# A change to a kernel

A Trainium2 kernel in raw Bass. Each change is traced through the code before it is run; then its result is given, and at the end why.

## The inputs

From the reference program:

~~~python
D_MODEL = 1024
BATCH = 1
SEQ = 512
DEPTH = 1
GRID_W = 64
CTX_LEN = 256
MIX_WIDTH = D_MODEL
HG_WIDTH = MIX_WIDTH // 2
HG_HEADS = 4
HG_KDIM = 128
HG_KEYS = HG_HEADS * HG_KDIM
HG_VDIM = HG_WIDTH // HG_HEADS
SC_WIDTH = MIX_WIDTH - HG_WIDTH
CONV_W = 3
CHUNK = 32
N_EXPERTS = 16
EC_CAPACITY = 2
EXPERT_DFF = 2 * D_MODEL
N_MOD = 6
EPS = 1e-6
IN_COLS = 3 * HG_KEYS + 2 * HG_WIDTH + 3 * SC_WIDTH
D_MIX = D_MODEL
HEAD_DIM = 64
RWKV_HEADS = 6
D_RWKV = RWKV_HEADS * HEAD_DIM
DECAY_LORA = 64
AAA_LORA = 64
GATE_LORA = 128
RWKV_LNX_EPS = 64e-5
MOBA_HEADS = 6
D_MOBA = MOBA_HEADS * HEAD_DIM
MOBA_BLOCK = 256
MOBA_TOPK = 3
MOBA_QCHUNK = 32
GMLP_GROUPS = 4
D_GMLP = GMLP_GROUPS * HEAD_DIM
GMLP_CHUNK = 128
D_FF = ((8 * D_MODEL // 3 + 255) // 256) * 256
NORM_EPS = 1e-6
A_COLS = 3 * D_RWKV + DECAY_LORA + AAA_LORA + GATE_LORA
B_COLS = 3 * D_MOBA
C_COLS = 2 * D_GMLP
D_IN = A_COLS + B_COLS + C_COLS
_first_inputs = second_inputs
_narrow_inputs = second_inputs
def setup_inputs(seed=0):
    out = dict(first_inputs(seed))
    for name, value in second_inputs(seed + 1).items():
        if name != "x":
            out[name + "_2"] = value
    for name, value in third_inputs(seed + 2).items():
        if name != "x":
            out[name + "_3"] = value
    return out
def setup_inputs(seed=0):
    import zlib
    import numpy as np
    out = dict(_drawn_inputs(seed))
    spreads = {}
    factors = {}
    for name, (base, spread) in spreads.items():
        noise = np.random.default_rng([zlib.crc32(name.encode()), seed]).standard_normal(out[name].shape)
        drawn = base * np.exp(spread * noise) if base else spread * noise
        out[name] = jnp.asarray(drawn.astype(out[name].dtype))
    for name, factor in factors.items():
        out[name] = (out[name] * factor).astype(out[name].dtype)
    return out
~~~

## The kernel

This version passes the check below. Parts that the changes do not touch are left out, as marked.

~~~python
from contextlib import ExitStack
import numpy as np
import concourse.bass as bass
from concourse import mybir
F32 = mybir.dt.float32
U32 = mybir.dt.uint32
I32 = mybir.dt.int32
ALU = mybir.AluOpType
ACT = mybir.ActivationFunctionType
AX = mybir.AxisListType
P = 128
D = 1024
T = 512
TC = 256
KD = D // P
TT = T // P
# ... lines 17 to 32 left out
RING = 3
EXP_CHUNKS = 3 * D * DFF1 // (P * P * WT)
PRODUCTS = [
# ... lines 36 to 40 left out
    ("win2", 24, 8, 4),
# ... lines 42 to 44 left out
    ("ffin2", 2 * NFF2, 8, 4),
# ... lines 46 to 52 left out
    ("ff1_3", 32, 8, 4),
# ... lines 54 to 88 left out
class Semaphores:
# ... lines 90 to 95 left out
    def next(self, reader, name, step=1):
        self.seen[reader, name] = self.seen.get((reader, name), 0) + step
        return self.seen[reader, name]
def three_blocks(nc, x_in, ctx_in, vec_in, const_in, levels_in, pos_in, w_in, out):
    with ExitStack() as stack:
        S = Semaphores(nc, stack)
        sb = lambda name, shape, dt=F32: stack.enter_context(nc.sbuf_tensor(name, shape, dt))
        ring = sb("ring", [P, RING, WT, P])
        X = sb("X", [P, KD, T])
        H = sb("H", [P, KD, T])
        A = sb("A", [P, ARENA, T])
# ... lines 107 to 148 left out
        def weight_tile(name, n, wide=1):
            g = CHUNK0[name] + n // WT
            if n % WT == 0:
                nc.tensor.wait_ge(S[f"loaded{g % RING}"], 16 * (g // RING + 1))
            v = ring[:, g % RING, n % WT:n % WT + wide, :]
# ... lines 154 to 167 left out
        def products_loop(name, moving, rounds, f0=0, k_tiles=8):
            per = WT // k_tiles
            assert (RING * per) % 4 == 0 and f0 % per == 0
            with nc.tensor.Fori(0, rounds) as i:
                for s in range(RING):
                    g = CHUNK0[name] + f0 // per + s
                    nc.tensor.wait_ge(S[f"loaded{g % RING}"], i * 16 + 16 * (g // RING + 1))
                    for j in range(per):
                        f = f0 + s * per + j
                        b = (BANK0[name] + f) % 4
                        nc.tensor.wait_ge(S[f"drained{b}"], i * (RING * per // 4) + bank_uses(name, f))
                        for k in range(k_tiles):
                            mm = nc.tensor.matmul(PS[:, b, :], ring[:, g % RING, j * k_tiles + k, :], moving(k),
# ... lines 181 to 184 left out
        def first_products(pe, name, raw, sums, norm_at=4):
            base = S.next("pe", "raw", 8) - 8
            banks = [open_bank(name, f) for f in range(4)]
            for k in range(8):
                pe.wait_ge(S["raw"], base + k + 1)
                for f in range(4):
                    mm = nc.tensor.matmul(banks[f], weight_tile(name, 8 * f + k), raw(k), start=k == 0, stop=k == 7)
# ... lines 192 to 195 left out
                if k == norm_at:
                    for n, tile in enumerate(sums):
                        pe.wait_ge(S["sumsq"], S.next("pe", "sumsq"))
                        nc.tensor.matmul(PS[:, 5 + n, :], mean, tile, start=True, stop=True).then_inc(S["mean"], 1)
        def other_products(name, moving, nf):
            rounds = (nf - 4) // (RING * WT // 8)
            f0 = 4 + rounds * (RING * WT // 8)
# ... lines 203 to 210 left out
        for _name, _pairs, _t, _s0, _s1, _pu in (("win2", 10, 32, 40, 44, 48), ("ffin2", 20, 32, 40, 44, 48),
                                                 ("ff1_3", 14, 40, 48, 36, 32)):
            quarter = lambda n: A[:, n:n + 2, :].rearrange("p a t -> p (a t)").rearrange("p (k t) -> p k t", t=TC)
            sums = lambda n: [A[:, n + j, :].rearrange("p (a b) -> p a b", b=P) for j in range(4)]
            part = lambda n: A[:, _pu + n // 2, n % 2 * TC:(n % 2 + 1) * TC]
            FAST[_name] = (at, _pairs, [quarter(_t + 2 * j) for j in range(4)], (sums(_s0), sums(_s1)),
# ... lines 217 to 219 left out
        def pair_weights(name, p):
            g = CHUNK0[name] + 1 + p // 2
            return g, blocks(ring[:, g % RING, 16 * (p % 2):16 * (p % 2) + 16, :].rearrange("q a b -> q a b"))
        def pair_bank(p, n):
            return PS[:, 4 * ((p + 1) % 2) + n, 0:TC]
        def fast_products(pe, name):
            u0, pairs, (T1, T2, T3, T4), S_, _ = FAST[name]
            base_t, base_h = S.next("pe", "tsum", 4) - 4, S.next("pe", "h_ready", 8) - 8
            for p in range(pairs):
                u = u0 + p
                g, (A11, A12, A21, A22) = pair_weights(name, p)
                S1, S2, S3, S4 = S_[p % 2]
                if p % 2 == 0:
                    pe.wait_ge(S[f"loaded{g % RING}"], 16 * (g // RING + 1))
                if p == 0:
                    pe.wait_ge(S["h_ready"], base_h + 4)
                if p == 1:
                    all_drained(pe, name, 4)
                if p >= 2:
                    pe.wait_ge(S["c11"], u - 1)
                def product(n, w, x, more=False):
                    for k in range(4):
                        mm = nc.tensor.matmul(pair_bank(p, n), w[:, k, :], x[:, k, :], start=k == 0 and not more,
                                              stop=k == 3, skip_group_check=more)
                        if n == k == 0 and not more and p % 2 == 0:
                            mm.then_inc(S["chunk_used"], 1)
                    mm.then_inc(S["quarter"], 1)
                product(0, A11, HQ[0][0])
                if p == 0:
                    pe.wait_ge(S["tsum"], base_t + 2)
                pe.wait_ge(S["wsum"], 3 * u + 2)
                product(1, S2, T2)
                if p == 0:
                    pe.wait_ge(S["tsum"], base_t + 3)
                if p >= 2:
                    pe.wait_ge(S["c21"], u - 1)
                product(2, S3, T3)
                if p >= 2:
                    pe.wait_ge(S["c12"], u - 1)
                product(3, S1, T1)
                if p == 0:
                    pe.wait_ge(S["h_ready"], base_h + 8)
                pe.wait_ge(S["p1"], u + 1)
                product(0, A12, HQ[1][0], True)
                pe.wait_ge(S["wsum"], 3 * u + 3)
                pe.wait_ge(S["c22"], u + 1)
                product(3, S4, HQ[1][1], True)
                if p == 0:
                    pe.wait_ge(S["tsum"], base_t + 4)
                product(2, A22, T4, True)
        def fast_inputs_dve(dve, name):
            T1, T2, T3, T4 = FAST[name][2]
            tt = nc.vector.tensor_tensor
            base = S.next("dve", "tsum", 4) - 4
            dve.wait_ge(S["h_ready"], S.next("dve", "h_ready", 0))
            tt(T1, HQ[0][1], HQ[0][0], ALU.subtract).then_inc(S["tsum"], 1)
            dve.wait_ge(S["tsum"], base + 1)
            tt(T2, HQ[1][1], T1, ALU.subtract).then_inc(S["tsum"], 1)
# ... lines 278 to 301 stand in the diff
            u = u0 + p
            act.wait_ge(S["quarter"], 7 * u + 1)
            nc.scalar.activation(p1, pair_bank(p, 0), ACT.Copy).then_inc(S["p1"], 1)
            act.wait_ge(S["quarter"], 7 * u + 5)
            nc.scalar.activation(dst[:, 0:TC], pair_bank(p, 0), func).then_inc(S["c11"], 1)
        def fast_out_dve(dve, name, p, one, two):
            u0, _, _, _, (p1, u2, u3) = FAST[name]
            u = u0 + p
            tt = nc.vector.tensor_tensor
            if u:
                dve.wait_ge(S["c21"], u)
# ... lines 313 to 326 stand in the diff
            tt(two[:, 0:TC], pair_bank(p, 2), u2, ALU.add).then_inc(S["c21"], 1)
        def fast_end(name):
            return FAST[name][0] + FAST[name][1]
        def link(eng, engine, ins):
            ins.then_inc(S[f"{engine}_step"], 1)
            eng.wait_ge(S[f"{engine}_step"], S.next(engine, f"{engine}_step"))
        def norm_squares(act, src, sq, n):
            for k in range(n):
                nc.scalar.activation(sq(k), src(k), ACT.Square).then_inc(S["squared"], 1)
        def norm_sum(pe, sq, n, bank, stat=None):
            for k in range(n):
                pe.wait_ge(S["squared"], S.next("pe", "squared"))
                mm = nc.tensor.matmul(bank, ones if stat is None else stat, sq(k), start=k == 0, stop=k == n - 1)
            mm.then_inc(S["summed"], 1)
        def norm_power(act, bank, r, width, eps_col=None, scale=None):
            act.wait_ge(S["summed"], S.next("act", "summed"))
            link(act, "act", nc.scalar.activation(r, bank, ACT.Ln, bias=eps if eps_col is None else eps_col,
                                                  scale=1.0 / width))
            nc.scalar.activation(r, r, ACT.Exp, scale=-0.5).then_inc(S["rstd"], 1)
        a = lambda n: A[:, n, :]
        Q, GB, ZF, I1, G1, GC, V1 = 0, 4, 8, 16, 20, 24, 28
        CZ = A[:, 32:38, :].rearrange("p a t -> p (a t)")
        HC = A[:, 38:42, :].rearrange("p a t -> p (a t)").rearrange("p (k t) -> p k t", t=TC)
        CX = A[:, 42:46, :].rearrange("p a t -> p (a t)").rearrange("p (k t) -> p k t", t=TC)
        MROW = lambda n: A[:, n // 2, (n % 2) * 2 * P:(n % 2 + 1) * 2 * P]
        RX, RC = a(46), A[:, 47, 0:TC]
        WIN1 = [(f, w) for f in ORDER1 for w in ((0, 1) if 4 <= f < 16 else (0,))]
        on_act = lambda f: f < 12 or 16 <= f < 20
        dest1 = lambda f: f + 4 if 4 <= f < 20 else f - 16 if 20 <= f < 24 else f
        CST = a(39), a(40)
        cstate = lambda h, d: CST[d][:, h * P:(h + 1) * P]
        CF = A[:, 24:28, :].rearrange("p a t -> p (a t)")
        CL = A[:, 28:32, :].rearrange("p a t -> p (a t)")
        CKEY = CZ[:, 0:8 * TC]
        CVAL = CZ[:, 8 * TC:12 * TC]
        def first_sync(sp):
            sp.dma_start(vec[:, :], vec_in).then_inc(S["inputs"], 16)
            sp.dma_start(con[:, :], const_in).then_inc(S["inputs"], 16)
            sp.dma_start(X[:, :, :], x_in).then_inc(S["inputs"], 16)
            sp.dma_start(CX, ctx_in).then_inc(S["inputs"], 16)
            for g in range(RING):
                sp.dma_start(ring[:, g, :, :], w_in[g].rearrange("p (a b) -> p a b", b=P)).then_inc(S[f"loaded{g}"], 16)
            def refill(g, begun):
                sp.wait_ge(S["chunk_used"], begun)
                sp.dma_start(ring[:, g % RING, :, :], w_in[g].rearrange("p (a b) -> p a b", b=P)
                             ).then_inc(S[f"loaded{g % RING}"], 16)
            def refill_loop(first, rounds, begun):
                with sp.Fori(0, rounds) as i:
                    for s in range(RING):
                        slot = (first + s) % RING
                        sp.wait_ge(S["chunk_used"], i * RING + (begun + s))
                        sp.dma_start(ring[:, slot, :, :], w_in[i * RING + (first + s)].rearrange("p (a b) -> p a b", b=P)
                                     ).then_inc(S[f"loaded{slot}"], 16)
            before = EXP_END // RING
            refill_loop(RING, before, 2)
            for g in range((before + 1) * RING, EXP_END + RING):
                refill(g, g - RING + 2)
            after = (NCHUNKS - EXP_END - RING) // RING
            refill_loop(EXP_END + RING, after, EXP_END + 3)
            for g in range(EXP_END + RING + after * RING, NCHUNKS):
                refill(g, g - RING + 3)
# ... lines 388 to 609 left out
        def running_sums_dve(dve, u):
# ... lines 611 to 616 left out
            if u % 2 == 0:
                nc.vector.tensor_copy(CU, PR)
                link(dve, "dve", nc.vector.tensor_tensor(r(RE), tot, r(PR), ALU.subtract))
            else:
                link(dve, "dve", nc.vector.tensor_tensor(RE, PR, LF, ALU.subtract))
                link(dve, "dve", nc.vector.tensor_tensor(r(CU), tot, r(RE), ALU.subtract))
# ... lines 623 to 721 left out
        def experts_tensor(pe):
            pe.sem_inc(S["hid_turned"], 4)
            g0 = CHUNK0["experts"]
            with pe.Fori(0, EXPERTS // 2) as i:
                for b in range(2):
                    at = lambda per, n: i * (2 * per) + (b * per + n)
                    chunk = [12 * b]
                    def arrive():
# ... lines 730 to 733 left out
                        elif 12 <= n < 20:
# ... lines 735 to 737 left out
                        pe.wait_ge(S[f"loaded{g % RING}"], i * (24 // RING * 16) + 16 * (g // RING + 1))
                        chunk[0] += 1
                        return ring[:, g % RING, :, :]
# ... lines 741 to 892 left out
        def first_dve(dve):
            dve.wait_ge(S["inputs"], 64)
            nc.vector.tensor_tensor(LBD, vcol("lb", 0, 8), vcol("lb", 8, 8), ALU.subtract).then_inc(S["lb_diff"], 1)
# ... lines 896 to 940 left out
            for b in range(8):
                if b < 4:
                    link(dve, "dve", nc.vector.tensor_copy(DUMMYC, c(CF, b)[:, TC - 1:TC]))
                    v = nc.vector.tensor_scalar(c(CF, b), c(CF, b), DUMMYC, -1.0, ALU.subtract, ALU.mult)
                else:
                    v = nc.vector.tensor_tensor(c(CF, b), c(CF, b), c(CL, b), ALU.subtract)
# ... lines 947 to 973 left out
            nc.vector.tensor_tensor(AFF, lg, wide(0), ALU.subtract).then_inc(S["rmax"], 1)
# ... lines 975 to 998 left out
                                    ccol("tok", 0, TT).unsqueeze(2).to_broadcast([P, TT, 2 * CAP]), ALU.is_equal
                                    ).then_inc(S["pick"], 1)
            nc.vector.memset(IDX[:, 2 * T:2 * T + 2 * CAP], -1.0)
            nc.vector.memset(PUT, 0.0).then_inc(S["put"], 1)
            nc.vector.memset(YS, 0.0).then_inc(S["y_out"], 1)
            for half in range(2):
                v = nc.vector.tensor_copy(IDX[:, half * T:(half + 1) * T], PS[:, 4 + half, :])
            link(dve, "dve", v)
            experts_dve(dve)
            nc.vector.tensor_tensor(GAIN12, vcol("norm_final", 0, 8), vcol("pre_mix", 0, 8), ALU.mult
                                    ).then_inc(S["gain12"], 1)
            for k in range(8):
                combined_dve(dve, k, EXPERTS // 2, 6)
            dve.wait_ge(S["comb_out"], 4 * EXPERTS + 8)
        DUMMYC = small[:, 252:253]
        R2 = a(52)
        LEVELS = con[:, COFF["blk_le"][0]:COFF["blk_le"][0] + 2 * INV_LEVELS * P]
        level = lambda n, turned: LEVELS[:, (turned * INV_LEVELS + n) * P:(turned * INV_LEVELS + n + 1) * P]
        as_tiles = lambda v: v.rearrange("p (a b) -> p a b", b=P)
        def pre_norm_act(act, gain, raw):
            for k in range(8):
                act.wait_ge(S["x_new"], S.next("act", "x_new"))
                nc.scalar.activation(raw(k), X[:, k, :], ACT.Identity, scale=vcol(gain, k)).then_inc(S["raw"], 1)
                nc.scalar.activation(H[:, k, :], X[:, k, :], ACT.Square).then_inc(S["xsq"], 1)
            power_act(act)
        def normed_input(pe):
            base, waited = S.next("pe", "h_ready", 8) - 8, set()
            def tile(k):
                if k not in waited:
                    pe.wait_ge(S["h_ready"], base + k + 1)
                    waited.add(k)
                return H[:, k, :]
            return tile
        def square_sum_dve(dve, sq, each):
            base = S.next("dve", "xsq", 8 * each) - 8 * each
            add = lambda to, of: nc.vector.tensor_tensor(sq(to), sq(to), sq(of), ALU.add)
            for k in range(0, 8, 2):
                dve.wait_ge(S["xsq"], base + each * (k + 2))
                v = add(k, k + 1)
            link(dve, "dve", v)
            add(0, 2)
            link(dve, "dve", add(4, 6))
            add(0, 4).then_inc(S["sumsq"], 1)
        def power_act(act):
            nc.scalar.preload_act_table(ACT.Ln)
# ... lines 1044 to 1054 stand in the diff
            S.next("dve", "h_ready", 8)
        def first_out_dve(dve, name, f, dst):
            bank, done = product_ready(dve, name, f)
            return nc.vector.tensor_tensor(dst, bank, R2, ALU.mult).then_inc(done, 1)
        def post_norm_tensor(pe, sq):
            pe.wait_ge(S["msum"], S.next("pe", "msum"))
            nc.tensor.matmul(PS[:, 5, :], mean, sq(0), start=True, stop=False)
            pe.wait_ge(S["msq"], S.next("pe", "msq", 8))
            nc.tensor.matmul(PS[:, 5, :], mean, sq(7), start=False, stop=True).then_inc(S["mean"], 1)
        def post_norm_dve(dve, name, gain, sq):
            for k in range(8):
                bank, done = product_ready(dve, name, k)
                dve.wait_ge(S["msq"], S.next("dve", "msq"))
                nc.vector.tensor_copy(H[:, k, :], bank).then_inc(done, 1)
                if 0 < k < 6:
                    link(dve, "dve", nc.vector.tensor_tensor(sq(0), sq(0), sq(k), ALU.add))
                elif k == 6:
                    nc.vector.tensor_tensor(sq(0), sq(0), sq(k), ALU.add).then_inc(S["msum"], 1)
            drained(dve, name, 7)
            dve.wait_ge(S["rstd"], S.next("dve", "rstd"))
            for k in range(9):
                if k < 8:
                    nc.vector.scalar_tensor_tensor(H[:, k, :], H[:, k, :], vcol(gain, k), R2, ALU.mult, ALU.mult
                                                   ).then_inc(S["scaled"], 1)
                if k:
                    dve.wait_ge(S["scaled"], S.next("dve", "scaled"))
                    nc.vector.tensor_tensor(X[:, k - 1, :], X[:, k - 1, :], H[:, k - 1, :], ALU.add
                                            ).then_inc(S["x_new"], 1)
        def post_norm_act(act, name, sq):
            for k in range(8):
                bank, _ = product_ready(act, name, k)
                nc.scalar.activation(sq(k), bank, ACT.Square).then_inc(S["msq"], 1)
            power_act(act)
        def block1_norms_act(act):
            act.wait_ge(S["gain12"], 1)
            for k in range(8):
                act.wait_ge(S["comb_out"], 4 * EXPERTS + k + 1)
                nc.scalar.activation(RAW(k), X[:, k, :], ACT.Identity, scale=GAIN12[:, k:k + 1]).then_inc(S["raw"], 1)
                nc.scalar.activation(H[:, k, :], X[:, k, :], ACT.Square).then_inc(S["xsq"], 1)
                nc.scalar.activation(a(32 + k), X[:, k, :], ACT.Square, scale=vcol("norm_final", k)).then_inc(S["xsq"], 1)
            S.next("act", "x_new", 8)
            nc.scalar.preload_act_table(ACT.Ln)
            act.wait_ge(S["mean"], S.next("act", "mean", 2))
            nc.scalar.activation(R2, PS[:, 6, :], ACT.Ln, bias=ccol("eps", 3))
            link(act, "act", nc.scalar.activation(a(50), PS[:, 5, :], ACT.Ln, bias=eps))
            nc.scalar.activation(R2, R2, ACT.Exp, scale=-0.5).then_inc(S["rstd"], 1)
            nc.scalar.activation(a(50), a(50), ACT.Exp, scale=-0.5).then_inc(S["rstd"], 1)
        def block1_norms_dve(dve):
            base = S.next("dve", "xsq", 16) - 16
            add = lambda t: nc.vector.tensor_tensor(t[0], t[0], t[1], ALU.add)
            one, two = lambda j, k: (H[:, j, :], H[:, k, :]), lambda j, k: (a(32 + j), a(32 + k))
            for k in range(0, 8, 2):
                dve.wait_ge(S["xsq"], base + 2 * k + 4)
                add(one(k, k + 1))
                v = add(two(k, k + 1))
            link(dve, "dve", v)
            add(one(0, 2))
            add(two(0, 2))
            add(one(4, 6))
            link(dve, "dve", add(two(4, 6)))
            link(dve, "dve", add(two(0, 4)))
# ... lines 1116 to 1123 stand in the diff
            S.next("dve", "h_ready", 8 + 3)
        def block1_out_dve(dve, k):
            if k == 0:
                dve.wait_ge(S["rstd"], S.next("dve", "rstd"))
            nc.vector.scalar_tensor_tensor(X[:, k, :], X[:, k, :], vcol("norm_final", k), a(50), ALU.mult, ALU.mult
                                           ).then_inc(S["x_new"], 1)
        RAW = lambda k: a(24 + k)
        RAW3 = lambda k: a(32 + k)
        PROB = A[:, 24:28, :]
        PT_ = (A[:, 28:32, :], A[:, 32:36, :])
        AMX, ANM, ASUM, AREC = (small[:, 256 + 32 * j:288 + 32 * j] for j in range(4))
        def attention_tensor(pe, h0, heads, parts, v_tok, rows):
            u0 = TT * h0
            def score(h, qt):
                n = (qt + 1) * P
                both = parts(h)
                for j, (q, k) in enumerate(both):
                    mm = nc.tensor.matmul(PS[:, qt, 0:n], q[:, qt * P:n], k[:, 0:n], start=j == 0, stop=j == len(both) - 1)
                mm.then_inc(S["att_scores"], 1)
            for qt in range(TT):
                score(0, qt)
            for h in range(heads):
                for qt in range(TT):
                    u = TT * h + qt
                    pe.wait_ge(S["att_probs"], u0 + u + 1)
                    if u >= 2:
                        pe.wait_ge(S["att_turned"], u0 + u - 1)
                    for kt in range(qt + 1):
                        mm = nc.tensor.transpose(PS[:, 4 + u % 2, kt * P:(kt + 1) * P], PROB[:, qt, kt * P:(kt + 1) * P], ident)
                    mm.then_inc(S["att_turn"], 1)
                    if h + 1 < heads:
                        score(h + 1, qt)
                pe.wait_ge(S["att_turned"], u0 + TT * h + TT)
                if h >= 2:
                    pe.wait_ge(S["att_heads"], h0 + h - 1)
                o = PS[rows(h), 6 + h % 2, :]
                for kt in range(TT):
                    mm = nc.tensor.matmul(o[:, kt * P:], v_tok(h, kt), PT_[h % 2][:, kt, kt * P:], start=kt == 0, stop=True,
                                          skip_group_check=kt > 0)
                mm.then_inc(S["att_out"], 1)
        def attention_act(act, h0, heads, scale, dest, rows):
            units, u0 = TT * heads, TT * h0
            def turned(u):
                h, qt = u // TT, u % TT
                act.wait_ge(S["att_turn"], u0 + u + 1)
# ... lines 1169 to 1175 left out
            for u in range(units):
                n = (u % TT + 1) * P
                act.wait_ge(S["att_max"], u0 + u + 1)
# ... lines 1179 to 1186 left out
        def attention_dve(dve, h0, heads, scale):
            u0 = TT * h0
            def normalise(u):
                dve.wait_ge(S["att_exp"], u0 + u + 1)
# ... lines 1191 to 1194 left out
            for u in range(TT * heads):
                qt = u % TT
                dve.wait_ge(S["att_scores"], u0 + u + 1)
# ... lines 1198 to 1212 left out
        def second_tensor(pe):
            first_products(pe, "win2", RAW, (H[:, 0, :], a(32)))
            fast_products(pe, "win2")
            pe.wait_ge(S["c11"], fast_end("win2"))
            pe.wait_ge(S["c21"], fast_end("win2"))
# ... lines 1218 to 1243 left out
            post_norm_tensor(pe, RAW)
            first_products(pe, "ffin2", RAW, (H[:, 0, :],))
            fast_products(pe, "ffin2")
            pe.wait_ge(S["hid2"], NFF2)
            products("ffout2", range(8), NFF2, lambda k: a(k))
            post_norm_tensor(pe, RAW)
        def second_act(act):
            block1_norms_act(act)
            for p in range(10):
                f = 4 + 2 * p
                fast_first_act(act, "win2", p, a(f), ACT.Gelu_apprx_tanh if f >= 20 else ACT.Copy)
                if f >= 20:
                    act.wait_ge(S["c21"], FAST["win2"][0] + p + 1)
# ... lines 1257 to 1268 left out
                nc.scalar.activation(MVTOK[:, :, j * P:(j + 1) * P], as_tiles(PS[:, 1 + j, :]), ACT.Copy
                                     ).then_inc(S["m_vtok"], 1)
            attention_act(act, 0, HEADS2, 64 ** -0.5, lambda h: A[half64(h), MQ + h // 2, :], half64)
            rwkv_act(act)
            post_norm_act(act, "wout2", RAW)
            pre_norm_act(act, "pre_ffn", RAW)
            for j in range(2):
                drained(act, "ffin2", 2 * j)
                nc.scalar.activation(a(22 + j), a(22 + j), ACT.Silu).then_inc(S["gated"], 1)
            u0 = FAST["ffin2"][0]
            for p in range(20):
                g = a(22 + p % 2)
                act.wait_ge(S["hid2"], p + 1)
                fast_first_act(act, "ffin2", p, g, ACT.Silu)
                act.wait_ge(S["c12"], u0 + p + 1)
                nc.scalar.activation(g[:, TC:], g[:, TC:], ACT.Silu).then_inc(S["gated"], 1)
            post_norm_act(act, "ffout2", RAW)
        def second_dve(dve):
            block1_norms_dve(dve)
            fast_inputs_dve(dve, "win2")
            for f in range(4):
                first_out_dve(dve, "win2", f, a(f))
            for p in range(10):
                fast_out_dve(dve, "win2", p, a(4 + 2 * p), a(5 + 2 * p))
                if p < 8:
                    block1_out_dve(dve, p)
            dve.wait_ge(S["c11"], fast_end("win2"))
            dve.wait_ge(S["quarter"], 7 * fast_end("win2"))
            dve.wait_ge(S["gelu"], 4)
            nc.vector.tensor_tensor(as_tiles(WS), as_tiles(vcol("ws", 0, 512)),
                                    ccol("le", 0, P).unsqueeze(1).to_broadcast([P, 4, P]), ALU.mult)
            dve.wait_ge(S["g_mean"], 1)
            for j in range(2):
                nc.vector.scalar_tensor_tensor(a(MG + j), PS[:, 4, :], -1.0 / (2 * P), a(MG + j), ALU.mult, ALU.add
                                               ).then_inc(S["g_centre"], 1)
            dve.wait_ge(S["rstd"], S.next("dve", "rstd"))
            for j in range(2):
                link(dve, "dve", nc.vector.scalar_tensor_tensor(a(MG + j), a(MG + j), vcol("ln_g", j), a(44), ALU.mult, ALU.mult))
                v = nc.vector.tensor_scalar(a(MG + j), a(MG + j), vcol("ln_b", j), None, ALU.add)
            v.then_inc(S["g_norm"], 1)
            dve.wait_ge(S["g_mix"], 1)
            for j in range(2):
                link(dve, "dve", nc.vector.tensor_tensor(as_tiles(GSQ[j]), as_tiles(PS[:, 4 + j, :]),
                                                         vcol("bs", j * P, P).unsqueeze(1).to_broadcast([P, TT, P]), ALU.add))
                nc.vector.tensor_tensor(a(MU + j), a(MU + j), GSQ[j], ALU.mult).then_inc(S["g_out"], 1)
# ... lines 1314 to 1320 stand in the diff
                first_out_dve(dve, "ffin2", 2 * j + 1, a(j))
            drained(dve, "ffin2", 3)
            for j in range(2):
                dve.wait_ge(S["gated"], j + 1)
                nc.vector.tensor_tensor(a(j), a(j), a(22 + j), ALU.mult).then_inc(S["hid2"], 1)
            def gated(p):
                dve.wait_ge(S["gated"], p + 3)
                dve.wait_ge(S["c21"], FAST["ffin2"][0] + p + 1)
                nc.vector.tensor_tensor(a(2 + p), a(2 + p), a(22 + p % 2), ALU.mult).then_inc(S["hid2"], 1)
            for p in range(20):
                fast_out_dve(dve, "ffin2", p, a(22 + p % 2), a(2 + p))
                if p:
                    gated(p - 1)
# ... lines 1334 to 1341 stand in the diff
        EX = ((37, 38, 39), (40, 41, 42), (43, 44, 45))
        BI, KX = (46, 47, 48), (KT2, KT2 + 1, KT2 + 2)
        KR = [A[:, 14 + 2 * p:16 + 2 * p, :].rearrange("p a t -> p (a t)").rearrange("p (c q t) -> p c q t", c=4, q=2)
              for p in range(3)]
        SC2 = [A[:, 22 + 4 * h:26 + 4 * h, :].rearrange("p c (q t) -> p c q t", q=4) for h in range(6)]
        tok384 = lambda v: v.rearrange("p a t -> p (a t)").rearrange("p (c i) -> p c i", c=4)
        TOK2 = (tok384(A[:, 49:52, :]), tok384(H[:, 0:3, :]), tok384(H[:, 3:6, :]))
        YI = (H[:, 6, :], H[:, 7, :], a(52))
        WU = (a(46)[:, 0:384], a(47)[:, 0:384])
        STATE = a(48)[:, 0:192].rearrange("p (a i) -> p a i", a=3)
        LM = small[:, 384:396].rearrange("p (a c) -> p a c", a=3)
        LE = small[:, 396:408].rearrange("p (a c) -> p a c", a=3)
        SCL = small[:, 408:420].rearrange("p (a c) -> p a c", a=3)
        def rwkv_tensor(pe):
            pe.wait_ge(S["lora_in"], 2)
            for f in range(6):
                bank = open_bank("lora2", f)
                rows = slice(0, 64) if f < 3 else slice(64, 128)
                nc.tensor.matmul(bank, vec[rows, VOFF["w2a2"][0] + f % 3 * P:VOFF["w2a2"][0] + (f % 3 + 1) * P],
                                 A[rows, LO, :], start=True, stop=True).then_inc(S["product"], 1)
            for p in range(3):
                pe.wait_ge(S["squared"], S.next("pe", "squared"))
                nc.tensor.matmul(PS[:, 4 + p, :], ones64, a(31 + p), start=True, stop=True).then_inc(S["kk_sum"], 1)
            n = 0
            for p in range(3):
                pe.wait_ge(S["prep"], p + 1)
                for src in (VT2 + p, BI[p], KX[p]):
                    if n == 0:
                        pe.wait_ge(S["kk_max"], 3)
                    if n >= 2:
                        pe.wait_ge(S["tok"], n - 1)
                    for c in range(4):
                        mm = nc.tensor.transpose(PS[:, 4 + n % 2, c * P:(c + 1) * P], a(src)[:, c * P:(c + 1) * P], ident)
                    mm.then_inc(S["tok_turn"], 1)
                    n += 1
            all_drained(pe, "lora2", 6)
            for h in range(6):
                rows, p = half64(h), h // 2
                for c in range(4):
                    m = 4 * h + c
                    if m >= 4:
                        pe.wait_ge(S["within_out"], m - 3)
                    s = slice(c * P, (c + 1) * P)
                    rhs = KR[p][rows, c, :, :].rearrange("p q t -> p (q t)")
                    nc.tensor.matmul(PS[:, m % 4, 0:256], a(BI[p])[rows, s], rhs, start=True, stop=True)
# ... lines 1387 to 1505 left out
        def rwkv_dve(dve):
            tmp = (a(22), a(23))
            for j in range(11):
                cur, t = a(j), tmp[j % 2]
                nc.vector.tensor_tensor(t[:, 1:], cur[:, :-1], cur[:, 1:], ALU.subtract)
# ... lines 1511 to 1521 left out
            for p in range(3):
# ... lines 1523 to 1528 left out
                link(dve, "dve", nc.vector.tensor_tensor(l, l, LM[:, p, :].unsqueeze(2).to_broadcast([P, 4, P]), ALU.subtract))
                nc.vector.tensor_tensor(a(SW[p]), a(LL[p]), a(SW[p]), ALU.subtract).then_inc(S["logs"], 1)
            link(dve, "dve", nc.vector.tensor_tensor(SCL, LE, LM, ALU.subtract))
            nc.vector.tensor_tensor(SCL[:, :, 0:3], SCL[:, :, 0:3], LM[:, :, 1:4], ALU.add).then_inc(S["scl_in"], 1)
            for p in range(3):
# ... lines 1534 to 1537 left out
                link(dve, "dve", nc.vector.tensor_scalar(a(31), b, 1.0, vcol("k_a", p), ALU.subtract, ALU.mult))
# ... lines 1539 to 1622 left out
        def third_tensor(pe):
            first_products(pe, "win3a", RAW, (H[:, 0, :],))
# ... lines 1625 to 1660 left out
            post_norm_tensor(pe, RAW)
            first_products(pe, "ff1_3", RAW3, (H[:, 0, :],))
            fast_products(pe, "ff1_3")
            pe.wait_ge(S["hidden3"], NFF3)
            products("ff2_3", range(8), NFF3, lambda k: a(k))
            post_norm_tensor(pe, RAW3)
        def third_act(act):
            pre_norm_act(act, "mix_pre3", RAW)
# ... lines 1669 to 1698 left out
            post_norm_act(act, "wout3", RAW)
            pre_norm_act(act, "mlp_pre3", RAW3)
            for p in range(14):
                fast_first_act(act, "ff1_3", p, a(4 + 2 * p), ACT.Copy)
            post_norm_act(act, "ff2_3", RAW3)
# ... lines 1704 to 1708 left out
        def third_dve(dve):
            pre_norm_dve(dve, RAW)
# ... lines 1711 to 1715 left out
            for dst, shift in ((SIN, 0.0), (COS, 0.25)):
                link(dve, "dve", nc.vector.tensor_scalar(a(NUM), a(ANG), 1 / (2 * np.pi), shift, ALU.mult, ALU.add))
                link(dve, "dve", nc.vector.tensor_scalar(a(NUM), a(NUM), ROUND, ROUND, ALU.add, ALU.subtract))
# ... lines 1719 to 1731 left out
                if f % 2:
                    bank, done = product_ready(dve, "uqkv3", f)
                    nc.vector.tensor_copy(third_uqkv(f), bank).then_inc(done, 1)
            for j in range(5):
                t = a(KROPE if j == 4 else QR + j)
                dve.wait_ge(S["swapped"], max(j, 1))
                link(dve, "dve", nc.vector.tensor_tensor(a(NUM), PS[:, (4, 5, 6, 7, 0)[j], :], a(SIN), ALU.mult))
                link(dve, "dve", nc.vector.tensor_tensor(t, t, a(COS), ALU.mult))
                nc.vector.tensor_tensor(t, t, a(NUM), ALU.add).then_inc(S["roped"], 1)
                dve.wait_ge(S["roped"], j + 1)
            attention_dve(dve, HEADS2, HEADS3, 192 ** -0.5)
            for k0 in range(0, 8, 2):
                for k in (k0, k0 + 1):
                    drained(dve, "win3b", 6 + k)
                    link(dve, "dve", nc.vector.tensor_tensor(a(GLU_A + k), a(GLU_A + k), a(GLU_B + k), ALU.mult))
                for tap in reversed(range(TAPS3)):
                    s = TAPS3 - 1 - tap
                    for k in (k0, k0 + 1):
                        u, y, w = a(GLU_A + k), a(GLU_B + k), vcol("conv3", k * TAPS3 + tap)
                        if s == 0:
                            v = nc.vector.tensor_scalar(y, u, w, vcol("conv_b", k), ALU.mult, ALU.add)
                        else:
                            n = k0 // 2 * 2 * (TAPS3 - 1) + 2 * s + (k - k0) - 1
                            dve.wait_ge(S["tap"], n)
                            v = nc.vector.scalar_tensor_tensor(y[:, s:], u[:, :T - s], w, y[:, s:], ALU.mult, ALU.add)
                        if s < TAPS3 - 1:
                            v.then_inc(S["tap"], 1)
                        else:
                            v.then_inc(S["conv"], 1)
            dve.wait_ge(S["conv_mean"], 1)
            for k in range(8):
                nc.vector.scalar_tensor_tensor(a(GLU_B + k), PS[:, 4, :], -1.0 / D, a(GLU_B + k), ALU.mult, ALU.add
                                               ).then_inc(S["conv_centre"], 1)
            all_drained(dve, "win3b", 30)
            for k in range(8):
                v = nc.vector.tensor_tensor(a(GA3 + k), a(GA3 + k), a(YA + k), ALU.mult)
            link(dve, "dve", v)
            dve.wait_ge(S["rstd"], S.next("dve", "rstd"))
            for k in range(8):
                nc.vector.scalar_tensor_tensor(a(GLU_B + k), a(GLU_B + k), vcol("ln3_g", k), R2, ALU.mult, ALU.mult
                                               ).then_inc(S["conv_norm"], 1)
            for k in range(8):
                bank, done = product_ready(dve, "pw3", k)
                nc.vector.scalar_tensor_tensor(a(GC3 + k), bank, vcol("b_pw2", k), a(GC3 + k), ALU.add, ALU.mult
                                               ).then_inc(done, 1)
# ... lines 1777 to 1783 stand in the diff
                nc.vector.scalar_tensor_tensor(a(f), bank, 0.0, R2, ALU.max, ALU.mult).then_inc(done, 1)
            for f in range(4):
                drained(dve, "ff1_3", f)
                nc.vector.tensor_tensor(a(f), a(f), a(f), ALU.mult).then_inc(S["hidden3"], 1)
            def squared_relu(p):
                dve.wait_ge(S["c11"], FAST["ff1_3"][0] + p + 1)
                dve.wait_ge(S["c21"], FAST["ff1_3"][0] + p + 1)
                for f in (4 + 2 * p, 5 + 2 * p):
                    nc.vector.scalar_tensor_tensor(a(f), a(f), 0.0, a(f), ALU.max, ALU.mult).then_inc(S["hidden3"], 1)
            for p in range(14):
                fast_out_dve(dve, "ff1_3", p, a(4 + 2 * p), a(5 + 2 * p))
                if p:
                    squared_relu(p - 1)
            squared_relu(13)
            post_norm_dve(dve, "ff2_3", "mlp_post3", RAW3)
# ... lines 1799 to 1804 stand in the diff
            first_sync(sp)
            for j in range(4):
                sp.wait_ge(S["x_new"], 32 + 2 * j + 2)
                sp.dma_start(out[:, 2 * j:2 * j + 2, :], X[:, 2 * j:2 * j + 2, :]).then_inc(S["stored"], 16)
            sp.wait_ge(S["stored"], 64)
        @block.tensor
        def _(pe):
            first_tensor(pe)
            second_tensor(pe)
            third_tensor(pe)
        @block.scalar
        def _(act):
            first_act(act)
            second_act(act)
            third_act(act)
        @block.vector
        def _(dve):
            first_dve(dve)
            second_dve(dve)
            third_dve(dve)
        @block.gpsimd
        def _(pool):
            second_pool(pool)
            third_pool(pool)
def columns(v):
    return np.ascontiguousarray(v.reshape(-1, P).T)
def tiles_fk(w):
    k, f = w.shape
    return w.reshape(k // P, P, f // P, P).transpose(1, 2, 0, 3).reshape(P, -1)
def chunks(*laid):
    a = np.concatenate(laid, axis=1) if len(laid) > 1 else laid[0]
    n = -(-a.shape[1] // (WT * P))
    if a.shape[1] < n * WT * P:
        a = np.concatenate([a, np.zeros((P, n * WT * P - a.shape[1]), a.dtype)], axis=1)
    return a.reshape(P, n, WT * P).transpose(1, 0, 2)
def weight_stream(i):
    w_in = i["w_in"][0].reshape(D, -1, P)[:, ORDER1].reshape(D, -1)
    ada = i["w_ada"][0].reshape(KD, P, 12, T).transpose(2, 1, 0, 3).reshape(12, P, WT * P)
    out = [ada, chunks(tiles_fk(w_in)), chunks(tiles_fk(i["w_out"][0]))]
    for e in range(EXPERTS):
        wide = lambda w: w.reshape(2, 4, P, DFF1 // T, T).transpose(3, 0, 2, 1, 4)
        gate_up = np.stack([wide(i["w_gate"][0, e]), wide(i["w_up"][0, e])], axis=4)
        down = i["w_down"][0, e].reshape(4, 4, P, D).transpose(0, 2, 1, 3).reshape(4, P, WT * P)
        out += [gate_up.reshape(8, P, WT * P), down]
    f = i["w_ffn_in_2"][0]
    half = f.shape[1] // 2
    pairs = np.stack([f[:, :half].reshape(D, NFF2, P), f[:, half:].reshape(D, NFF2, P)], axis=2).reshape(D, -1)
    out += [chunks(tiles_fk(i["w_in_2"][0])), chunks(tiles_fk(i["w_out_2"][0])), chunks(tiles_fk(pairs)),
# ... lines 1853 to 1937 left out
~~~

## The check

Each version is built for the chip and then run in the instruction-level simulator with its race detector on. The run must end, and the outputs must be finite and agree with the reference within bounds. A version can fail by a data race, a semaphore race, a deadlock, NaN or inf, wrong values, a read of memory that it has not written, or a refusal by the build. The simulator fills memory that was never written with NaN and refuses most reads of bytes that still belong to an earlier tile.

## Change 1, to the kernel above

~~~diff
--- before.py
+++ after.py
@@ -278,24 +278,20 @@
             tt(T3, HQ[1][1], HQ[0][1], ALU.subtract).then_inc(S["tsum"], 1)
             dve.wait_ge(S["tsum"], base + 2)
             tt(T4, HQ[1][0], T2, ALU.subtract).then_inc(S["tsum"], 1)
-        def fast_weights_dve(dve, name, p, step):
+        def fast_weights_pool(pool, name):
             u0, pairs, _, S_, _ = FAST[name]
-            if p >= pairs:
-                return
-            u = u0 + p
-            g, (A11, A12, A21, A22) = pair_weights(name, p)
-            S1, S2, S3, S4 = S_[p % 2]
-            tt = nc.vector.tensor_tensor
-            if step == 0:
-                dve.wait_ge(S[f"loaded{g % RING}"], 16 * (g // RING + 1))
-                if p >= 2:
-                    dve.wait_ge(S["quarter"], 7 * (u - 1))
+            tt = nc.gpsimd.tensor_tensor
+            for p in range(pairs):
+                u = u0 + p
+                g, (A11, A12, A21, A22) = pair_weights(name, p)
+                S1, S2, S3, S4 = S_[p % 2]
+                pool.wait_ge(S[f"loaded{g % RING}"], 16 * (g // RING + 1))
+                if p:
+                    pool.wait_ge(S["quarter"], 7 * (u - 1) + 2 if p == 1 else 7 * (u - 1))
+                link(pool, "pool", tt(S1, A21, A22, ALU.add))
+                tt(S2, S1, A11, ALU.subtract).then_inc(S["wsum"], 1)
                 tt(S3, A11, A21, ALU.subtract).then_inc(S["wsum"], 1)
-                link(dve, "dve", tt(S1, A21, A22, ALU.add))
-            elif step == 1:
-                tt(S2, S1, A11, ALU.subtract).then_inc(S["wsum"], 1)
-            else:
-                dve.wait_ge(S["wsum"], 3 * u + 2)
+                pool.wait_ge(S["wsum"], 3 * u + 1)
                 tt(S4, A12, S2, ALU.subtract).then_inc(S["wsum"], 1)
         def fast_first_act(act, name, p, dst, func):
             u0, _, _, _, (p1, _, _) = FAST[name]
@@ -313,14 +309,11 @@
             dve.wait_ge(S["p1"], u + 1)
             dve.wait_ge(S["quarter"], 7 * u + 2)
             link(dve, "dve", tt(u2, pair_bank(p, 1), p1, ALU.add))
-            fast_weights_dve(dve, name, p + 1, 0)
             dve.wait_ge(S["quarter"], 7 * u + 3)
             tt(u3, pair_bank(p, 2), u2, ALU.add).then_inc(S["u3"], 1)
-            fast_weights_dve(dve, name, p + 1, 1)
             dve.wait_ge(S["quarter"], 7 * u + 4)
             dve.wait_ge(S["u3"], u + 1)
             tt(two[:, TC:], pair_bank(p, 3), u3, ALU.add).then_inc(S["c22"], 1)
-            fast_weights_dve(dve, name, p + 1, 2)
             dve.wait_ge(S["quarter"], 7 * u + 6)
             tt(one[:, TC:], pair_bank(p, 3), u2, ALU.add).then_inc(S["c12"], 1)
             dve.wait_ge(S["quarter"], 7 * u + 7)
@@ -1044,11 +1037,8 @@
             act.wait_ge(S["mean"], S.next("act", "mean"))
             link(act, "act", nc.scalar.activation(R2, PS[:, 5, :], ACT.Ln, bias=eps))
             nc.scalar.activation(R2, R2, ACT.Exp, scale=-0.5).then_inc(S["rstd"], 1)
-        def pre_norm_dve(dve, raw, fast=None):
+        def pre_norm_dve(dve, raw):
             square_sum_dve(dve, lambda k: H[:, k, :], 1)
-            if fast:
-                for step in range(3):
-                    fast_weights_dve(dve, fast, 0, step)
             dve.wait_ge(S["rstd"], S.next("dve", "rstd"))
             for k in range(8):
                 nc.vector.tensor_tensor(H[:, k, :], raw(k), R2, ALU.mult).then_inc(S["h_ready"], 1)
@@ -1116,8 +1106,6 @@
             add(one(0, 4)).then_inc(S["sumsq"], 1)
             dve.wait_ge(S["sumsq"], S.next("dve", "sumsq"))
             nc.vector.scalar_tensor_tensor(a(32), H[:, 0, :], eps, a(32), ALU.mult, ALU.add).then_inc(S["sumsq"], 1)
-            for step in range(3):
-                fast_weights_dve(dve, "win2", 0, step)
             dve.wait_ge(S["rstd"], S.next("dve", "rstd"))
             for k in range(8):
                 nc.vector.tensor_tensor(H[:, k, :], RAW(k), R2, ALU.mult).then_inc(S["h_ready"], 1)
@@ -1314,7 +1302,7 @@
             attention_dve(dve, 0, HEADS2, 64 ** -0.5)
             rwkv_dve(dve)
             post_norm_dve(dve, "wout2", "post_mix", RAW)
-            pre_norm_dve(dve, RAW, "ffin2")
+            pre_norm_dve(dve, RAW)
             fast_inputs_dve(dve, "ffin2")
             for j in range(2):
                 first_out_dve(dve, "ffin2", 2 * j, a(22 + j))
@@ -1334,8 +1322,12 @@
             gated(19)
             post_norm_dve(dve, "ffout2", "post_ffn", RAW)
         def second_pool(pool):
+            pool.wait_ge(S["sumsq"], 2)
+            fast_weights_pool(pool, "win2")
             pool.wait_ge(S["x_new"], 8)
             pool.dma_start(LEVELS, levels_in).then_inc(S["levels"], 16)
+            pool.wait_ge(S["sumsq"], 3)
+            fast_weights_pool(pool, "ffin2")
         C = float(np.exp(-0.5))
         MID, END = P // 2 - 1, P - 1
         SW, LL, KK = (22, 23, 24), (25, 26, 27), (28, 29, 30)
@@ -1777,7 +1769,7 @@
                 drained(dve, "pw3", k)
                 nc.vector.tensor_tensor(a(GC3 + k), a(GC3 + k), a(GA3 + k), ALU.add).then_inc(S["merged"], 1)
             post_norm_dve(dve, "wout3", "mix_post3", RAW)
-            pre_norm_dve(dve, RAW3, "ff1_3")
+            pre_norm_dve(dve, RAW3)
             fast_inputs_dve(dve, "ff1_3")
             for f in range(4):
                 bank, done = product_ready(dve, "ff1_3", f)
@@ -1799,6 +1791,8 @@
         def third_pool(pool):
             pool.wait_ge(S["x_new"], 24)
             pool.dma_start(a(COS).bitcast(I32), pos_in.partition_broadcast(P)).then_inc(S["positions"], 16)
+            pool.wait_ge(S["sumsq"], 5)
+            fast_weights_pool(pool, "ff1_3")
         block = stack.enter_context(nc.Block())
         @block.sync
         def _(sp):
~~~

### Trace

1. The diff, hunk by hunk.
 - `fast_weights_dve` becomes `fast_weights_pool`, a loop over all pairs. S1..S4 move from VectorE to GpSimd, S1 is chained through `S["pool_step"]`, S2 now increments `wsum` before S3, and S4 waits for `3*u + 1` instead of `3*u + 2`. A wait `7 * (u - 1) + 2` is added at p=1.
 - `fast_out_dve` drops its three calls for pair p+1.
 - `pre_norm_dve` loses `fast`, and `block1_norms_dve` loses the pair 0 sums of win2.
 - The ffin2 caller changes to match.
 - `second_pool` gains a `sumsq` 2 wait with win2, and a `sumsq` 3 wait with ffin2, around the LEVELS DMA.
 - The ff1_3 caller changes to match.
 - `third_pool` gains a `sumsq` 5 wait with ff1_3.

2. Operand legality. `ring` is F32 SBUF and `S_` are views of `A`, also F32 SBUF. The four `tt` calls use the same views as before, with add or subtract. The Trainium skill (GPSIMD Engine Reference) bars PSUM and says each core serves its own 16 partitions. No PSUM operand appears here: `pair_bank` stays with PE, ACT and DVE. The semaphore name `pool_step` is new, and how `Semaphores` creates names is in left-out lines. `link` forms the name from its engine argument, and nothing printed lists fixed names.

3. Dependencies inside Pool. For pair u, S1 is followed by a wait on `pool_step`, so S2 reads a finished S1. S2 then raises `wsum` to 3u+1 and S3 raises it to 3u+2. S4 reads S2 and waits for 3u+1. Can S3's increment meet that wait instead? Each Q7 core takes its share of S3 after its share of S2, and an instruction completes when all eight cores have. S3 therefore cannot complete before S2, and the first increment is S2's. S4 does not read S3, so S3 may still be running.

4. PE against `wsum`. For u=0 PE waits for 2 before `product(1, S2, T2)`; that means S2 and S3 are complete, and S1 before them. It waits for 3 before `product(3, S4, ...)`. For u=1 the values are 5 and 6; for win2's last pair, with u0=0 if win2 is first in FAST, u=9 gives 29 and 30. The reordering of S2 and S3 leaves both thresholds with the same contents.

5. Reuse of the sum buffers. Pair p writes `S_[p % 2]`, last read by PE in pair p-2. Seven `quarter` increments occur per pair, so the end of pair p-2 is 7*(u-1). Taking u0=0: p=2 waits for 7, p=5 for 28, p=9 for 56. Pair 7 ends at 8*7=56, so the last case also fits. Pool's own S4 of pair p-2 lies before that count, since `product(3, S4, ...)` consumed it.

6. Does p=1 need more than the +2? In ff1_3, `_s1` is 36, so the set covers a(36..39), which is RAW3(4..7). These are read by PE in `first_products` and by DVE in `H = raw(k)*R2`. Quarter 7*u0+2 is the completion of `product(1, S2, T2)` of pair 0. PE issued that after `tsum` base+2, and DVE produces T2 after all eight H multiplications. PE's first products precede it in matmul order, which the Trainium skill (TensorE: Matmul & The Clock Gate) states is also completion order. ACT wrote RAW3 before `raw` reached its count. The +2 is what keeps Pool off RAW3, and the order holds. In win2 and ffin2 the set is a(44..47), outside RAW at 24..31.

7. First write at p=0. win2 writes a(40..43) after `sumsq` 2. The increments are 1 from `add(one(0, 4))` and 2 from the `scalar_tensor_tensor` on a(32). PE's own counting over win2 (two sums), ffin2, win3a and ff1_3 gives 2, 3, 4, 5, so 3 and 5 name the right norms. Behind `sumsq` 2 stand DVE's earlier instructions, ACT's sixteen `xsq`, and `comb_out` from the experts. DVE performed the old pair 0 writes at exactly this place. For ffin2, `sumsq` 3 follows `post_norm_dve` of wout2, which needed every wout2 product. For ff1_3, a(48..51) is written after `sumsq` 5, behind wout3's products in the same way. T1..T4 lie at a(40..47) there, so no overlap with set 0.

8. Ring slots. Can SP refill a slot while Pool still reads it? `refill` is released by the first matmul of the following chunk. Chunk g holds two pairs, and PE ends the second after `wsum` 3u+3, which follows all four Pool reads of A11, A12, A21, A22. Pool finishes the chunk, then PE, then `chunk_used`, then the DMA. In the other direction Pool waits for `loaded` 16*(g//RING+1), and the increment of g+3 on that semaphore cannot start until Pool has passed, so two DMAs never fill one count together.

9. Progress. win2 on Pool needs `sumsq` 2, which DVE reaches without `wsum`. At p=0 Pool needs only the chunk. PE reaches pair 0's second quarter with pair 0's sums and tsum, so p=1 is released. PE pair 1 then needs `wsum` 5, supplied without waiting for pair 1's quarters. At p=2 Pool waits for 7, pair 0's end, which depends on `p1`, `c22` and pair 0's sums only. Chunks arrive ahead through three slots. The LEVELS DMA now follows Pool's win2 work; `x_new` 8 comes from DVE at p=0..7 and needs no levels. `x_new` 24 is 8+8+8, and ffin2's sums are finished before it. No cycle appears.

10. Waits removed from DVE. The lost ones are `loaded`, `quarter` 7*(u-1), one link and `wsum`. The remaining code in `fast_out_dve` waits for 7u+2 directly, then 7u+3, +4, +6 and +7, with a link on u2 and the `u3` wait. The overwrite of `p1` by ACT in the next pair is behind PE's `c22` wait, which follows the u2 read. Nothing in the printed lines leaned on the dropped waits.

11. Later writers of a(40..47) after the fast part. DVE waits for `quarter` 7*fast_end. ACT in win2's last pairs (f=20, 22) waits for `c21`, hence for +7. In ffin2 it waits for `c12`, hence for quarter +6, after S4 was used. All lie behind Pool's last access.

12. Weighing. The riskiest new access is Pool's p=1 write of a(36..39) in ff1_3 over RAW3, closed by `7 * (u - 1) + 2`. Next is S4 on `3*u + 1`, closed by in-order completion. The remaining doubt is the left-out semaphore class and hidden arena users. The forecast is a pass.

Verdict before the run: it passes the check (chance of passing: 87 in 100).

### Result

The version passed the check. It also gave the right result on a Trainium2 chip.

## Why change 1 passed

A near version failed with a data race:

~~~text
RaceCondition: Single-core race (core 0)
WRITE(A) without proper synchronization with prior op READ(A) which is PE instruction #6105, but this WRITE is only synchronized with PE instructions through #6085.
Prior Instruction I-5671 :  PE Matmult out=[dt.float32@PS_set+1024:[[4096, 128], [1, 512]]] in=[dt.float32@A_set+18432:[[27136, 128], [1, 512]], dt.float32@ring_set+3584:[[12288, 128], [1, 128]]] start_tensor_calc=False stop_tensor_calc=False tile_size=(128, 128) tile_position=(0, 0) 
[cut]
~~~

From that version to this one:

~~~diff
--- before.py
+++ after.py
@@ -287,6 +287,6 @@
                 S1, S2, S3, S4 = S_[p % 2]
                 pool.wait_ge(S[f"loaded{g % RING}"], 16 * (g // RING + 1))
-                if p >= 2:
-                    pool.wait_ge(S["quarter"], 7 * (u - 1))
+                if p:
+                    pool.wait_ge(S["quarter"], 7 * (u - 1) + 2 if p == 1 else 7 * (u - 1))
                 link(pool, "pool", tt(S1, A21, A22, ALU.add))
                 tt(S2, S1, A11, ALU.subtract).then_inc(S["wsum"], 1)
~~~

The tightest place is pair 1 of `ff1_3`. Its sums go to `S_[1]`, which with `_s1` 36 is `a(36..39)`, the same bytes as `RAW3(4..7)`. `first_products` reads those as moving operands, and DVE reads them in `H = raw(k) * R2`.

The near version waited on `quarter` only for `p >= 2`, so pair 1 had only `sumsq` 5, the chunk and Pool's own order behind it. Its message names a PE matmul reading `A_set+18432`. With 512 elements per tile that is `a(36)`, or `RAW3(4)`. The weight at `ring_set+3584` is tile 28 = 8*3+4, so f=3, k=4. PE was ordered only through #6085, while the read is #6105. The writer is likely Pool's pair 1 `S1`, since the message does not name it.

The present line waits for `7 * (u - 1) + 2`. That count comes from `product(1, S2, T2)` of pair 0. PE issues it after all first products, and the TensorE page states that matmuls complete in program order. The product also follows `tsum` base+2, and DVE makes T2 only after all eight H writes, so DVE's reads are covered too.

The deciding rule, that a new writer must be ordered after every old reader, comes from the message; the waits come from the code.

The trace in hindsight. The forecast was right. Step 6 decided it: it found the overlap of `a(36..39)` with `RAW3(4..7)` and closed both the PE and the DVE reads. Two steps are false. Step 9 says pair 0's end "depends on `p1`, `c22` and pair 0's sums only". It also needs `h_ready` base+4 and base+8 and `tsum` base+2 to base+4; none of these waits on Pool, so progress holds. Step 11 says that all the later writes lie behind Pool's last access, but a `c21` or `c12` wait of one pair covers only Pool's sums up to that pair: at f=20 (pair 8) Pool may still be making pair 9's sums. The printed ACT write right after the `c12` wait in the `ffin2` loop goes to `a(22)` or `a(23)`, outside the sum buffers; what ACT writes at f=20 in win2 right after the `c21` wait is in left-out lines. Steps 2, 7 and 11 rest partly on left-out lines: the `Semaphores` class and other users of the arena. The simulator pass settles those for this build, and the chip gave the right result.

To carry over. When scratch writes move to another engine and run ahead, compare each buffer set with the buffers the preceding stage still reads, and find a wait that covers every reader for the first use of each set, not only for its reuse.
